# A change to a kernel

A Trainium2 kernel in raw Bass for eight cores. Each change is traced through the code before it is run; then its result is given, and at the end why.

## The inputs

From the reference program:

~~~python
D_MODEL = 1024
BATCH = 16
SEQ = 256
DEPTH = 1
DEC_BATCH = 8
DEC_SEQ = 1024
PAST_LEN = 512
GRID_W = 64
N_DIFF_HEADS = 6
DIFF_HEAD_DIM = 64
DIFF_V_DIM = 2 * DIFF_HEAD_DIM
N_FOURIER_HEADS = 4
FOURIER_HEAD_DIM = 64
D_FOURIER = N_FOURIER_HEADS * FOURIER_HEAD_DIM
D_ATTN = N_DIFF_HEADS * DIFF_V_DIM
D_MIX = D_FOURIER + D_ATTN
D_QK = N_DIFF_HEADS * 2 * DIFF_HEAD_DIM
D_IN = D_FOURIER + 2 * D_QK + D_ATTN
D_FF = 2816
CONV_W = 3
ROPE_THETA = 10000.0
EPS = 1e-6
Q_BLOCK = 128
def setup_inputs(seed: int = 0) -> dict:
    key = jax.random.key(seed)
    ks = jax.random.split(key, 26)
    f32 = jnp.float32
    def nrm(k, shape, s):
        return jax.random.normal(k, shape, f32) * s
    return {
        'x_prompt': nrm(ks[0], (BATCH, SEQ, D_MODEL), 1.0),
        'x_sample': nrm(ks[1], (DEC_BATCH, DEC_SEQ, D_MODEL), 1.0),
        'cache_k': nrm(ks[2], (DEC_BATCH, DEPTH, N_DIFF_HEADS, PAST_LEN, 2, DIFF_HEAD_DIM), 1.0),
        'cache_v': nrm(ks[3], (DEC_BATCH, DEPTH, N_DIFF_HEADS, PAST_LEN, DIFF_V_DIM), 1.0),
        'c': nrm(ks[4], (DEC_BATCH, D_MODEL), 1.0),
        'c_ctx': nrm(ks[5], (D_MODEL,), 1.0),
        'norm1_g': 1.0 + nrm(ks[6], (DEPTH, D_MODEL), 0.02),
        'norm2_g': 1.0 + nrm(ks[7], (DEPTH, D_MODEL), 0.02),
        'w_ada': nrm(ks[8], (DEPTH, D_MODEL, 6 * D_MODEL), 0.5 * D_MODEL ** -0.5),
        'b_ada': nrm(ks[9], (DEPTH, 6 * D_MODEL), 0.02),
        'w_in': nrm(ks[10], (DEPTH, D_MODEL, D_IN), D_MODEL ** -0.5),
        'q_norm_g': 1.0 + nrm(ks[11], (DEPTH, DIFF_HEAD_DIM), 0.02),
        'k_norm_g': 1.0 + nrm(ks[12], (DEPTH, DIFF_HEAD_DIM), 0.02),
        'lam_q1': nrm(ks[13], (DEPTH, DIFF_HEAD_DIM), 0.1),
        'lam_k1': nrm(ks[14], (DEPTH, DIFF_HEAD_DIM), 0.1),
        'lam_q2': nrm(ks[15], (DEPTH, DIFF_HEAD_DIM), 0.1),
        'lam_k2': nrm(ks[16], (DEPTH, DIFF_HEAD_DIM), 0.1),
        'subln_g': 1.0 + nrm(ks[17], (DEPTH, DIFF_V_DIM), 0.02),
        'w_out': nrm(ks[18], (DEPTH, D_MIX, D_MODEL), D_MIX ** -0.5),
        'w_gate': nrm(ks[19], (DEPTH, D_MODEL, D_FF), D_MODEL ** -0.5),
        'w_up': nrm(ks[20], (DEPTH, D_MODEL, D_FF), D_MODEL ** -0.5),
        'conv_w': nrm(ks[21], (DEPTH, CONV_W, D_FF), CONV_W ** -0.5),
        'conv_b': nrm(ks[22], (DEPTH, D_FF), 0.02),
        'w_down': nrm(ks[23], (DEPTH, D_FF, D_MODEL), D_FF ** -0.5),
    }
~~~

## The kernel

This version passes the check below. Parts that the changes do not touch are left out, as marked.

~~~python
import numpy as np
import ml_dtypes
import concourse.bass as bass
import concourse.mybir as mybir
from concourse.bass_utils import run_bass_kernel_spmd
from contextlib import ExitStack
F32 = mybir.dt.float32
BF16 = mybir.dt.bfloat16
AF = mybir.ActivationFunctionType
ALU = mybir.AluOpType
D = 1024
H = 6
DFF = 2816
NFC = DFF // 128
# ... lines 15 to 17 left out
NTOK = 1536
NV = 171
V_BADA, V_N1, V_N2, V_CS, V_CC, V_CW, V_CB, V_QG, V_KG, V_SG = 0, 48, 56, 64, 72, 80, 146, 168, 169, 170
def build_nc():
    nc = bass.Bass("TRN2", target_bir_lowering=False)
    def din(name, shape, dt=F32):
        return nc.dram_tensor(name, list(shape), dt, kind="ExternalInput").ap()
    def dout(name, shape, dt=F32):
        return nc.dram_tensor(name, list(shape), dt, kind="ExternalOutput").ap()
    xT = din("xT", [128, 3, 8, 512])
    ck = din("ck", [128, H, 512])
    cv = din("cv", [128, 4, 768])
# ... lines 30 to 33 left out
    w_out = din("w_out", [128, 8, D])
# ... lines 35 to 43 left out
    nkT = dout("nkT", [128, H, 512])
    nv = dout("nv", [2, H, 256, 128])
    es = ExitStack()
    with es:
        def sb(name, shape, dt=F32):
            return es.enter_context(nc.sbuf_tensor(name, list(shape), dt))
        def sem(name):
            return es.enter_context(nc.semaphore(name))
        ps_all = es.enter_context(nc.psum_tensor("ps_all", [128, 4096], F32))
        def bank(i, n=512, off=0):
# ... lines 54 to 60 stand in the diff
        sT = sb("sT", [128, 8, 2], BF16)
        lam_t = sb("lam_t", [128, 8])
        lamb = sb("lamb", [128, 256])
        epsc = sb("epsc", [128, 1])
        tmp16 = sb("tmp16", [128, 3, 16])
        dftc = sb("dftc", [128, 256], BF16)[:]
# ... lines 67 to 73 stand in the diff
            for s_ in shape[1:]:
                n *= s_
            if dt == F32:
                assert off + 4 * n <= ARENA_BYTES
                ap = arena[:, off // 4: off // 4 + n]
            else:
                assert off + 2 * n <= ARENA_BYTES
                ap = arena[:, off // 4: off // 4 + n // 2].bitcast(BF16)
            if len(shape) == 3:
                ap = ap.rearrange("p (a b) -> p a b", a=shape[1])
            elif len(shape) == 4:
                ap = ap.rearrange("p (a b c) -> p a b c", a=shape[1], b=shape[2])
            return ap
        x = [carve(b * 16384, [128, 8, 512]) for b in range(3)]
        hT = carve(49152, [128, 8, NTOK], BF16)
# ... lines 89 to 132 stand in the diff
        wu_r = [carve(R0 + 67584 + i * 4096 + 2048, [128, 8, 128], BF16) for i in range(NGU)]
        sq2 = [carve(R0 + 92160 + i * 1024, [128, 512], BF16) for i in range(3)]
        rstd2 = [carve(R0 + 95232 + i * 2048, [128, 512]) for i in range(2)]
        xn2 = [carve(R0 + 99328 + i * 2048, [128, 512]) for i in range(2)]
        t1f = [carve(R0 + 104448 + i * 6144, [128, NTOK]) for i in range(2)]
        wd_off = [116736, 122368, 67584 + 16896, 67584, 67584 + 5632, 67584 + 11264, 116736, 122368]
        wd = [carve(R0 + o_, [128, NFC, 128], BF16) for o_ in wd_off]
        neglam = lam_t[:, 5:6]
        sgs = lam_t[:, 6:7]
        d_vec, d_cbf, d_lamb = [sem("d_" + n) for n in ("vec", "cbf", "lamb")]
# ... lines 143 to 146 left out
        d_rope, d_dftc, d_dftp, d_dfts, d_vc, d_wout, d_ck = [
            sem("d_" + n) for n in ("rope", "dftc", "dftp", "dfts", "vc", "wout", "ck")]
# ... lines 149 to 157 left out
        ada_ev = sem("ada_ev")
# ... lines 159 to 180 left out
        v_eva = sem("v_eva")
        v_evd = sem("v_evd")
        v_cast = sem("v_cast")
        fu_mm = sem("fu_mm")
        fu_eva = sem("fu_eva")
        fu_evd = sem("fu_evd")
        f2_mm = sem("f2_mm")
        f2_eva = sem("f2_eva")
        f2_evd = sem("f2_evd")
# ... lines 190 to 205 stand in the diff
        sq2_ok = sem("sq2_ok")
        ss2_mm = sem("ss2_mm")
        ln2_ok = sem("ln2_ok")
# ... lines 209 to 223 left out
        for u, (m, b) in enumerate(order):
            units.append(("q", m, b, u))
            if (m, b) in ((5, 2), (7, 2), (9, 2), (11, 2)):
                units.append(("ada", 2 + (m - 5) // 2))
# ... lines 228 to 232 left out
        def rope_before(u):
            last = [x_ for x_ in range(6, u - 1) if order[x_][1] < 2 and x_ % 2 == u % 2]
            return rope_no(last[-1]) + 1 if last else 0
        def kp_no(u):
# ... lines 237 to 302 stand in the diff
            return (6 * f + i) % 8
        def taps(ap, a, e):
            return ap[:, 1024:1536].rearrange("p (s t) -> p s t", s=2)[:, :, a:e]
        def pe_program(h):
            def ada_part(j, slots, landed, done, bk):
                for qq in range(4):
                    h.wait_ge(landed[qq], done)
                    for c2 in range(2):
                        c = 2 * qq + c2
                        for k in range(8):
                            ins = h.matmul(bank(bk, 2, 2 * c), slots[qq][:, k, c2 * 128:(c2 + 1) * 128], sT[:, k, :], start=(k == 0), stop=(k == 7))
                    ins.then_inc(ada_mm, 1)
            def sumsq1(b):
                h.wait_ge(sq1_ok, 2 * b + 2)
                for k in range(8):
                    ins = h.matmul(bank(b), ones_bf, sq1[:, k, :], start=(k == 0), stop=(k == 7))
                ins.then_inc(ss1_mm, 1)
# ... lines 320 to 326 left out
            for t in range(NU + 4):
# ... lines 328 to 346 left out
                if step[0] == "q":
# ... lines 348 to 358 left out
                    for k in range(8):
                        ins = h.matmul(bank(u % 3), win_slots[g % 3][:, k, mc * 128:(mc + 1) * 128], hT[:, k, b * 512:(b + 1) * 512],
# ... lines 361 to 368 left out
            for i in range(12):
                B6, B7 = (6, 7) if i % 2 == 0 else (3, 4)
# ... lines 371 to 379 left out
                for k in range(8):
                    ins = h.matmul(bank(B7), hT[:, k, i * 128:(i + 1) * 128], win_slots[1][:, k, :], start=(k == 0), stop=(k == 7))
                ins.then_inc(v_mm, 1)
# ... lines 383 to 385 left out
            for i in range(12):
                if i == 3:
                    h.wait_ge(v_eva, 12)
                    h.wait_ge(v_evd, 12)
# ... lines 390 to 393 left out
                for fc in range(2):
                    ins = h.matmul(bank(i % 4, 256, fc * 256), xfT[:, fc, i * 128:(i + 1) * 128], dftc, start=True, stop=True)
                ins.then_inc(fu_mm, 1)
# ... lines 397 to 399 left out
            for n, (fc, tiles, table, ns, tok0, c0, ncol) in enumerate(f2):
# ... lines 401 to 407 left out
                for jl, j in enumerate(tiles):
                    for cs in range(2):
                        ins = h.matmul(bank(n % 4, ncol), u_tok[:, j, fc * 256 + cs * 128: fc * 256 + cs * 128 + 128],
# ... lines 411 to 488 stand in the diff
                b, m = j // 8, j % 8
                if j >= 4:
                    h.wait_ge(x1_ok, j - 3)
                for k in range(8):
                    ins = h.matmul(bank(j % 4), wout[:, k, m * 128:(m + 1) * 128], mixT[:, k, b * 512:(b + 1) * 512],
                                   start=(k == 0), stop=(k == 7))
                ins.then_inc(op_mm, 1)
# ... lines 496 to 499 left out
            def gate_block(f, b):
# ... lines 501 to 510 left out
                for k in range(8):
                    ins = h.matmul(bank(ffn_bank(f, b)), wg_r[f % NGU][:, k, :], hT[:, k, b * 512:(b + 1) * 512], start=(k == 0), stop=(k == 7))
                ins.then_inc(g_mm, 1)
            def up_block(f, b):
# ... lines 515 to 518 left out
                for k in range(8):
                    ins = h.matmul(bank(ffn_bank(f, 3 + b)), wu_r[f % NGU][:, k, :], hT[:, k, b * 512:(b + 1) * 512], start=(k == 0), stop=(k == 7))
# ... lines 521 to 533 left out
            for j in range(24):
# ... lines 535 to 540 left out
                for f in range(NFC):
# ... lines 542 to 545 left out
                    ins = h.matmul(bank(down_bank(j)), wd[d_][:, f, :], uT[:, f, b * 512:(b + 1) * 512], start=(f == 0), stop=(f == NFC - 1))
# ... lines 547 to 549 left out
        def act_program(h):
# ... lines 551 to 559 left out
            def h_odd(b):
# ... lines 561 to 565 left out
                for k in range(5, 8):
                    h.activation(out=hT[:, k, b * 512:(b + 1) * 512], in_=xn[b][:, k, :], func=AF.Identity,
                                 scale=G1[:, k, cnd:cnd + 1], bias=mods[:, 0, k, cnd:cnd + 1]).then_inc(h_a, 1)
# ... lines 569 to 579 left out
            for t in range(NU + 4):
                c_ = q_unit(t - 2)
                if c_ and c_[0] >= 2:
# ... lines 583 to 588 left out
                    h.activation(out=ln_r[r], in_=bank(3 + r), func=AF.Ln, bias=epsc[:]).then_inc(ln_ok, 1)
                    h.wait_ge(ln_ok, v + 1)
                    h.activation(out=ln_r[r], in_=ln_r[r], func=AF.Exp, scale=-0.5).then_inc(rs_ok, 1)
                s_ = q_unit(t - 1)
                if s_:
                    m, b, u = s_
                    h.wait_ge(pj_mm, u + 1)
                    if m < 2:
                        h.activation(out=xfT[:, m, b * 512:(b + 1) * 512], in_=bank(u % 3), func=AF.Copy).then_inc(xf_cp, 1)
                    else:
# ... lines 599 to 601 left out
                        h.activation(out=sq_r[u % 2], in_=bank(u % 3), func=AF.Square).then_inc(sq_ok, 1)
                if c_ and c_[0] >= 2:
                    m, b, u = c_
                    if b < 2:
# ... lines 606 to 608 left out
                        h.activation(out=qnb_r[u % 2], in_=qn_r[u % 2], func=AF.Copy).then_inc(cast_ok, 1)
                    elif m >= 8:
                        h.wait_ge(qn_ok, u - 5)
                        h.activation(out=kT_own[:, m - 8, 1024:1536], in_=kst_r[(m - 8) % 2], func=AF.Copy).then_inc(kc_ok, 1)
            for i in range(12):
# ... lines 614 to 620 stand in the diff
                        h.wait_ge(d_nv[i % 2], 16)
                    h.activation(out=vst_r[i % 2][:, 0:256], in_=bank(B6, 256), func=AF.Copy).then_inc(v_eva, 1)
            h.wait_ge(v_cast, 4)
            h.wait_ge(qk_ok, 24)
            for i in range(0, 12, 2):
                h.wait_ge(fu_mm, i + 1)
                h.activation(out=u_tok[:, i, :], in_=bank(i % 4), func=AF.Copy).then_inc(fu_eva, 1)
            for n, (fc, tiles, table, ns, tok0, c0, ncol) in enumerate(f2):
# ... lines 629 to 689 stand in the diff
                if b == 2:
                    h.wait_ge(xn2_ok, 8)
                h.activation(out=rstd2[b % 2], in_=bank(4 + b % 2), func=AF.Ln, scale=1.0 / D, bias=epsc[:]).then_inc(ln2_ok, 1)
                h.wait_ge(ln2_ok, b + 1)
                h.activation(out=rstd2[b % 2], in_=rstd2[b % 2], func=AF.Exp, scale=-0.5).then_inc(rs2_ok, 1)
            def h2_odd(b, k):
                cnd = 0 if b < 2 else 1
                h.wait_ge(xn2_ok, 8 * b + k + 1)
                h.activation(out=hT[:, k, b * 512:(b + 1) * 512], in_=xn2[k % 2], func=AF.Identity,
                             scale=G2[:, k, cnd:cnd + 1], bias=mods[:, 3, k, cnd:cnd + 1]).then_inc(h2_a, 1)
            for j in range(24):
# ... lines 701 to 704 left out
                h.activation(out=sq2[j % 3], in_=x[b][:, m, :], func=AF.Square).then_inc(sq2_ok, 1)
# ... lines 706 to 725 left out
        def dve_program(h):
# ... lines 727 to 776 left out
            for t in range(NU + 4):
                d = q_unit(t - 4)
                if d and d[0] >= 2 and d[1] < 2:
                    m, b, u = d
                    w = rope_no(u)
                    dst = qT if m < 8 else kT_own
                    hh = m - 2 if m < 8 else m - 8
# ... lines 784 to 786 left out
                    h.tensor_tensor(out=qn_r[r], in0=bank(5), in1=sinT[:, b * 512:(b + 1) * 512], op=ALU.mult).then_inc(t2_ok, 1)
                    h.wait_ge(t2_ok, w + 1)
                    h.tensor_tensor(out=dst[:, hh, b * 512:(b + 1) * 512], in0=t1_r[r], in1=qn_r[r], op=ALU.add).then_inc(qk_ok, 1)
                c_ = q_unit(t - 2)
                if c_ and c_[0] >= 2:
# ... lines 792 to 795 left out
                    if b == 2 and m < 8:
                        h.scalar_tensor_tensor(out=qT[:, m - 2, 1024:1536], in0=bank(u % 3), scalar=gcol, in1=ln_r[r], op0=ALU.mult, op1=ALU.mult).then_inc(qn_ok, 1)
                    elif b == 2:
# ... lines 799 to 801 left out
                        h.scalar_tensor_tensor(out=kst_r[m % 2], in0=bank(u % 3), scalar=gcol, in1=ln_r[r], op0=ALU.mult, op1=ALU.mult).then_inc(qn_ok, 1)
                    else:
                        w = rope_no(u)
                        if rope_before(u) > 0:
                            h.wait_ge(qk_ok, rope_before(u))
                        h.scalar_tensor_tensor(out=qn_r[r], in0=bank(u % 3), scalar=gcol, in1=ln_r[r], op0=ALU.mult, op1=ALU.mult).then_inc(qn_ok, 1)
                        h.wait_ge(qn_ok, u - 5)
# ... lines 809 to 819 stand in the diff
                        h.wait_ge(d_nv[i % 2], 16)
# ... lines 821 to 827 stand in the diff
                h.tensor_copy(out=u_tok[:, i, :], in_=bank(i % 4)).then_inc(fu_evd, 1)
            for n, (fc, tiles, table, ns, tok0, c0, ncol) in enumerate(f2):
# ... lines 830 to 879 stand in the diff
                h.wait_ge(rs2_ok, b + 1)
                if n >= 2 and k % 2 == 1:
                    h.wait_ge(h2_a, n // 2)
                if n >= 2 and k % 2 == 0:
                    h.wait_ge(h2_d, n // 2)
                h.tensor_tensor(out=xn2[k % 2], in0=x[b][:, k, :], in1=rstd2[b % 2], op=ALU.mult).then_inc(xn2_ok, 1)
                if k % 2 == 0:
                    h.wait_ge(xn2_ok, n + 1)
                    h.tensor_scalar(out=hT[:, k, b * 512:(b + 1) * 512], in0=xn2[0], scalar1=G2[:, k, cnd:cnd + 1],
                                    scalar2=mods[:, 3, k, cnd:cnd + 1], op0=ALU.mult, op1=ALU.add).then_inc(h2_d, 1)
            h.wait_ge(s_G, 2)
            for j in range(24):
# ... lines 892 to 894 left out
                h.scalar_tensor_tensor(out=x[b][:, m, :], in0=bank(j % 4), scalar=mods[:, 2, m, cnd:cnd + 1], in1=x[b][:, m, :],
                                       op0=ALU.mult, op1=ALU.add).then_inc(x1_ok, 1)
# ... lines 897 to 901 left out
            for f in range(NFC):
# ... lines 903 to 906 left out
                gs = ps_all[:, g0 * 512:g0 * 512 + 1024]
# ... lines 908 to 919 left out
            for j in range(24):
# ... lines 921 to 923 left out
                h.scalar_tensor_tensor(out=x[b][:, d_, :], in0=bank(down_bank(j)), scalar=mods[:, 5, d_, cnd:cnd + 1], in1=x[b][:, d_, :],
                                       op0=ALU.mult, op1=ALU.add).then_inc(y_ok, 1)
        def pool_program(h):
# ... lines 927 to 933 left out
            def load_win(g):
                if g >= 3:
                    h.wait_ge(pj_mm, last_unit(g - 3) + 1)
                h.dma_start(out=win_slots[g % 3], in_=w_in[g]).then_inc(d_win[g % 3], 16)
# ... lines 938 to 947 left out
            load_win(4)
            load_wa1(4)
            load_wa1(5)
# ... lines 951 to 957 stand in the diff
            h.wait_ge(v_cast, 4)
            h.wait_ge(d_nk[0], 48)
            h.wait_ge(d_nk[1], 48)
            h.wait_ge(kc_ok, 6)
            h.dma_start(out=wout, in_=w_out).then_inc(d_wout, 16)
            def load_gu(f):
                if f >= NGU:
# ... lines 965 to 971 stand in the diff
            for d_ in range(2):
                h.dma_start(out=wd[d_], in_=w_down[d_]).then_inc(d_wd[d_], 16)
            for f in range(NGU, NFC):
# ... lines 975 to 981 left out
        def sp_program(h):
            h.dma_start(out=vec[:], in_=vecT).then_inc(d_vec, 16)
            h.dma_start(out=cbf[:], in_=c_bf).then_inc(d_cbf, 16)
# ... lines 985 to 991 left out
            h.dma_start(out=ropeT, in_=c_rope).then_inc(d_rope, 16)
            h.dma_start(out=dftc, in_=c_dftc).then_inc(d_dftc, 16)
            h.dma_start(out=dftp, in_=c_dftp).then_inc(d_dftp, 16)
            for hh in range(H):
                h.wait_ge(qn_ok, kst_unit(hh) - 5)
                h.dma_start(out=nkT[:, hh, :], in_=kst_r[hh % 2]).then_inc(d_nk[hh % 2], 16)
            for ti in range(4):
                pi, tt = ti // 2, ti % 2
                h.wait_ge(v_eva, 9 + ti)
                h.wait_ge(v_evd, 9 + ti)
                h.dma_start(out=nv[pi, :, tt * 128:(tt + 1) * 128, :].rearrange("h s d -> s h d"),
                            in_=vst_r[ti % 2].rearrange("p (h d) -> p h d", d=128)).then_inc(d_nv[ti % 2], 16)
            h.wait_ge(v_mm, 12)
            h.wait_ge(qk_ok, 24)
            h.dma_start(out=dfts, in_=c_dfts).then_inc(d_dfts, 16)
# ... lines 1007 to 1015 left out
        def kst_unit(hh):
            return order.index((8 + hh, 2))
# ... lines 1018 to 1023 left out
def _consts():
    bf = ml_dtypes.bfloat16
    blk = np.zeros((128, 128), np.float32)
# ... lines 1027 to 1040 stand in the diff
    inv = 10000.0 ** (-np.arange(16) / 16.0)
    half = d // 32
    f = j % 16
# ... lines 1044 to 1048 left out
    rope = np.stack([cosT, sinT], 1).astype(np.float32)
# ... lines 1050 to 1052 left out
    for hh in range(2):
        C[hh * 64:(hh + 1) * 64, hh * 64:(hh + 1) * 64] = np.cos(a)
        Sn[hh * 64:(hh + 1) * 64, hh * 64:(hh + 1) * 64] = np.sin(a)
    dftc = np.concatenate([C, Sn], 1).astype(bf)
    def posdft(n):
# ... lines 1058 to 1061 left out
        return m.reshape(n // 128, 128, 2 * n).transpose(1, 0, 2).astype(bf)
    return dict(c_bf=cbf, c_rope=rope, c_dftc=dftc, c_dfts=posdft(1024), c_dftp=posdft(256))
_CACHE = {}
def _in_maps(inp):
    f = lambda a: np.ascontiguousarray(np.asarray(a, dtype=np.float32))
# ... lines 1067 to 1081 left out
    for i in range(NCORES):
        vt = np.zeros((128, NV), np.float32)
# ... lines 1084 to 1090 left out
        vt[:, V_QG] = np.tile(np.asarray(inp["q_norm_g"][0], np.float32), 2)
        vt[:, V_KG] = np.tile(np.asarray(inp["k_norm_g"][0], np.float32), 2)
# ... lines 1093 to 1114 left out
~~~

## The check

Each version is built for the chip and then run in the instruction-level simulator with its race detector on. The run must end, and the outputs must be finite and agree with the reference within bounds. A version can fail by a data race, a semaphore race, a deadlock, NaN or inf, wrong values, a read of memory that it has not written, or a refusal by the build. The simulator fills memory that was never written with NaN and refuses most reads of bytes that still belong to an earlier tile. The race detector takes semaphore waits and drains, with what follows from them, as order. Queue order serves between TensorE's matmuls and transposes, except in the row-tile case below; on another engine it does not order a compute instruction's write after an earlier compute instruction's read, whatever the distance. It also counts as data races, when nothing orders them, two engines on one PSUM bank and 32-partition quadrant, reads included; two matmuls from different row tiles of one tiling mode into one bank and quadrant; and two Pool instructions in which different Q7 cores both read or both write the same 16 partitions, the cores being counted from each operand's start partition. A wait on an engine's compute instruction covers its earlier compute instructions. Most reads of SBUF or PSUM bytes last written under another tensor's name are refused, padding included.

## Change 1, to the kernel above

~~~diff
--- before.py
+++ after.py
@@ -54,7 +54,7 @@
             return ps_all[:, i * 512 + off: i * 512 + off + n]
         vec = sb("vec", [128, NV])
         cbf = sb("cbf", [128, 4, 128], BF16)
-        blk64, ones_bf, mean128, perm = cbf[:, 0, :], cbf[:, 1, :], cbf[:, 2, :], cbf[:, 3, :]
+        blk64, ones_bf, ident, perm = cbf[:, 0, :], cbf[:, 1, :], cbf[:, 2, :], cbf[:, 3, :]
         mods = sb("mods", [128, 6, 8, 2])
         G1 = sb("G1", [128, 8, 2])
         G2 = sb("G2", [128, 8, 2])
@@ -67,7 +67,7 @@
         dftp = sb("dftp", [128, 2, 512], BF16)[:]
         lamjunk = sb("lamjunk", [128, 128])
         R0 = 73728
-        ARENA_BYTES = R0 + 129024
+        ARENA_BYTES = R0 + 129312
         arena = sb("arena", [128, ARENA_BYTES // 4])
         def carve(off, shape, dt=F32):
             n = 1
@@ -89,44 +89,48 @@
         mixT = hT
         wa0 = [carve(R0 + q * 4096, [128, 8, 256], BF16) for q in range(8)]
         sq1 = carve(R0 + 53248, [128, 8, 512], BF16)
-        xn = [carve(R0 + o_, [128, 8, 512]) for o_ in (36864, 86016, 102400)]
-        rstd1 = [carve(R0 + 118784 + b * 2048, [128, 512]) for b in range(3)]
+        xn = [carve(R0 + o_, [128, 8, 512]) for o_ in (36864, 86304, 102688)]
+        rstd1 = [carve(R0 + 119072 + b * 2048, [128, 512]) for b in range(3)]
         wa1 = [carve(R0 + q * 4096, [128, 8, 256], BF16) for q in range(4)]
-        V_own = carve(R0, [128, 12, 768], BF16)
-        qT = carve(R0 + 18432, [128, 6, NTOK], BF16)
-        kT_own = carve(R0 + 36864, [128, 6, NTOK], BF16)
-        xfT = carve(R0 + 55296, [128, 2, NTOK], BF16)
-        win_slots = [carve(R0 + 61440 + i * 8192, [128, 8, 512], BF16) for i in range(3)]
-        sq_r = [carve(R0 + 86016 + i * 1024, [128, 512], BF16) for i in range(2)]
-        qnb_r = [carve(R0 + 88064 + i * 1024, [128, 512], BF16) for i in range(2)]
-        ln_r = [carve(R0 + 90112 + i * 2048, [128, 512]) for i in range(2)]
-        qn_r = [carve(R0 + 94208 + i * 2048, [128, 512]) for i in range(2)]
-        t1_r = [carve(R0 + 98304 + i * 2048, [128, 512]) for i in range(2)]
-        ropeT = carve(R0 + 102400, [128, 2, 1024])
+        V_own = carve(R0, [128, 12, 6, 130], BF16)
+        qT = carve(R0 + 18720, [128, 6, NTOK], BF16)
+        kT_own = carve(R0 + 37152, [128, 6, NTOK], BF16)
+        xfT = carve(R0 + 55584, [128, 2, NTOK], BF16)
+        win_slots = [carve(R0 + 61728 + i * 8192, [128, 8, 512], BF16) for i in range(3)]
+        sq_r = [carve(R0 + 86304 + i * 1024, [128, 512], BF16) for i in range(2)]
+        qnb_r = [carve(R0 + 88352 + i * 1024, [128, 512], BF16) for i in range(2)]
+        ln_r = [carve(R0 + 90400 + i * 2048, [128, 512]) for i in range(2)]
+        qn_r = [carve(R0 + 94496 + i * 2048, [128, 512]) for i in range(2)]
+        t1_r = [carve(R0 + 98592 + i * 2048, [128, 512]) for i in range(2)]
+        ropeT = carve(R0 + 102688, [128, 2, 1024])
         cosT, sinT = ropeT[:, 0, :], ropeT[:, 1, :]
-        vst_r = [carve(R0 + 112640 + i * 3072, [128, 768]) for i in range(2)]
-        kst_r = [carve(R0 + 118784 + i * 2048, [128, 512]) for i in range(2)]
-        kT_cache = carve(R0 + 122880, [128, 6, 512], BF16)
-        V_cache = carve(R0 + 61440, [128, 4, 768], BF16)
-        dfts = carve(R0 + 67584, [128, 8, 2048], BF16)
-        u_tok = carve(R0 + 100352, [128, 12, 512], BF16)
-        E_r = [carve(R0 + 67584 + i * 2048, [128, 2, 512], BF16) for i in range(3)]
-        o3 = R0 + 73728
-        zcS = [carve(o3 + i * 2048, [128, 512]) for i in range(2)]; o3 += 4096
-        ocS = [carve(o3 + i * 2048, [128, 512]) for i in range(2)]; o3 += 4096
-        ofS = carve(o3, [128, 512]); o3 += 2048
-        osqS = carve(o3, [128, 512], BF16); o3 += 1024
-        olnS = carve(o3, [128, 512]); o3 += 2048
-        oP = o3
-        NPS = 3
-        zcP = [[carve(oP + (c * NPS + s_) * 1024, [128, 256]) for s_ in range(NPS)] for c in range(2)]; oP += 2 * NPS * 1024
-        ocP = [[carve(oP + (c * NPS + s_) * 1024, [128, 256]) for s_ in range(NPS)] for c in range(2)]; oP += 2 * NPS * 1024
-        ofP = [carve(oP + s_ * 1024, [128, 256]) for s_ in range(NPS)]; oP += NPS * 1024
-        oX = R0 + 55296
-        olnP = [carve(oX + s_ * 1024, [128, 256]) for s_ in range(NPS)]
-        osqP = [carve(oX + 3072 + s_ * 512, [128, 256], BF16) for s_ in range(NPS)]
-        wout = carve(R0 + 104448, [128, 8, D], BF16)
-        assert oP <= R0 + 104448
+        vst_r = [carve(R0 + 112928 + i * 3072, [128, 768]) for i in range(2)]
+        kst_r = [carve(R0 + 119072 + i * 2048, [128, 512]) for i in range(2)]
+        kT_cache = carve(R0 + 123168, [128, 6, 512], BF16)
+        V_cache = carve(R0 + 61728, [128, 4, 6, 130], BF16)
+        dfts = carve(R0 + 67968, [128, 8, 2048], BF16)
+        u_tok = carve(R0 + 100736, [128, 12, 512], BF16)
+        NE = 8
+        E_r = [carve(R0 + 67968 + i * 2048, [128, 2, 512], BF16) for i in range(NE)]
+        oS = R0 + 67968 + NE * 2048
+        OS = [carve(oS + i * 4128, [128, 8, 129]) for i in range(2)]
+        oS += 2 * 4128
+        w_r = [carve(oS + i * 2048, [128, 4, 128]) for i in range(2)]
+        oS += 2 * 2048
+        wsq = carve(oS, [128, 4, 128])
+        oS += 2048
+        on_r = [carve(oS + i * 1024, [128, 4, 128], BF16) for i in range(2)]
+        oS += 2 * 1024
+        rz = [carve(oS + i * 128, [128, 8]) for i in range(2)]
+        rho = [carve(oS + i * 128 + 32, [128, 4]) for i in range(2)]
+        rsq = [carve(oS + i * 128 + 48, [128, 4]) for i in range(2)]
+        ssq = [carve(oS + i * 128 + 64, [128, 4]) for i in range(2)]
+        vv = [carve(oS + i * 128 + 80, [128, 4]) for i in range(2)]
+        rs = [carve(oS + i * 128 + 96, [128, 4]) for i in range(2)]
+        tsc = [carve(oS + i * 128 + 112, [128, 4]) for i in range(2)]
+        oS += 256
+        assert oS <= R0 + 104736
+        wout = carve(R0 + 104736, [128, 8, D], BF16)
         uT = carve(R0, [128, NFC, NTOK], BF16)
         NGU = 6
         wg_r = [carve(R0 + 67584 + i * 4096, [128, 8, 128], BF16) for i in range(NGU)]
@@ -190,16 +194,21 @@
         qk_mm = sem("qk_mm")
         e_ok = sem("e_ok")
         av_mm = sem("av_mm")
-        ab_a = sem("ab_a")
-        ab_d = sem("ab_d")
-        fz = sem("fz")
-        fzl = sem("fzl")
-        fo = sem("fo")
-        f_of = sem("f_of")
+        s_ones = sem("s_ones")
+        o_mm = sem("o_mm")
+        o_ev = sem("o_ev")
+        f_rz = sem("f_rz")
+        f_rho = sem("f_rho")
+        f_rsq = sem("f_rsq")
+        f_w = sem("f_w")
         f_sq = sem("f_sq")
-        f_mm = sem("f_mm")
+        f_ss = sem("f_ss")
+        f_vv = sem("f_vv")
         f_ln = sem("f_ln")
         f_rs = sem("f_rs")
+        f_t = sem("f_t")
+        f_on = sem("f_on")
+        f_tr = sem("f_tr")
         f_ok = sem("f_ok")
         op_mm = sem("op_mm")
         x1_ok = sem("x1_ok")
@@ -237,66 +246,60 @@
             return sum(1 for x_ in range(6, u) if order[x_][1] == 2 and order[x_][0] >= 8)
         def last_unit(g):
             return max(u for u in range(42) if order[u][0] // 4 == g)
-        groups = [(hh, 1024 + 256 * p_, 256, p_) for p_ in range(2) for hh in range(H)] \
-            + [(hh, qb * 512, 512, None) for qb in range(2) for hh in range(H)]
+        groups = []
+        for hh in range(H):
+            groups.append(("s", hh, 0))
+            groups.append(("p", hh, 1024))
+        for hh in range(H):
+            groups.append(("s", hh, 512))
+        NG = len(groups)
         aun = []
-        for gi, (hh, q0, nq, p_) in enumerate(groups):
-            nt = 2 if nq == 256 else 12
+        for gi, (kind, hh, q0) in enumerate(groups):
+            nt = 12 if kind == "s" else 2
             for ti in range(nt):
                 aun.append((gi, ti, ti == 0, ti == nt - 1))
         NA = len(aun)
         pairs = [(0, 1), (2, 3)]
-        fin_at = [[] for _ in range(NA + 1)]
-        mean_bank = {}
-        pending = []
-        for u, (gi, ti, first, last) in enumerate(aun):
-            small = groups[gi][2] == 256
-            if last:
-                pending.append([3 if small else 5, "c1", gi])
-                pending.append([4 if small else 5, "c2", gi])
-            for ev in list(pending):
-                if ev not in pending:
-                    continue
-                if ev[0] > 0:
-                    ev[0] -= 1
-                    continue
-                pending.remove(ev)
-                if ev[1] == "c1":
-                    mean_bank[ev[2]] = (6 if gi % 2 == 0 else 4) if small else pairs[(u + 1) % 2][0]
-                fin_at[u].append((ev[1], ev[2]))
-                if not small and ev[1] == "c1":
-                    twin = [e2 for e2 in pending if e2[1] == "c2" and e2[2] == ev[2]][0]
-                    pending.remove(twin)
-                    fin_at[u].append(("c2", ev[2]))
-        for ev in pending:
-            if ev[1] == "c1":
-                mean_bank[ev[2]] = pairs[NA % 2][0]
-            fin_at[NA].append((ev[1], ev[2]))
-        def means_before(t, banks):
-            done = [x[1] for u in range(max(0, t - 2)) for x in fin_at[u] if x[0] == "c1" and mean_bank[x[1]] in banks]
-            return max(done) + 1 if done else 0
-        def fin_bufs(g):
-            if groups[g][2] == 256:
-                s_ = g % NPS
-                return zcP[0][s_], zcP[1][s_], ocP[0][s_], ocP[1][s_], ofP[s_], osqP[s_], olnP[s_]
-            return zcS[0], zcS[1], ocS[0], ocS[1], ofS, osqS, olnS
-        def oz_banks(g):
-            if groups[g][2] == 256:
-                bO, bZ = (4, 5) if g % 2 == 0 else (6, 7)
-                return bank(bO, 256, 0), bank(bO, 256, 256), bank(bZ, 256, 0), bank(bZ, 256, 256)
-            return bank(4), bank(5), bank(6), bank(7)
-        def k_tile(g, ti):
-            hh, q0, nq, p_ = groups[g]
-            j = 8 + 2 * p_ + ti if nq == 256 else ti
-            if nq == 512 and ti >= 8:
+        av_at = []
+        end_step = [0] * NG
+        u_next = 0
+        while u_next < NA:
+            t = len(av_at)
+            here = []
+            while u_next < NA and u_next <= t - 2 and len(here) < (2 if t - u_next > 2 else 1):
+                gi, ti, first, last = aun[u_next]
+                if first and gi > 0 and t < end_step[gi - 1] + 2:
+                    break
+                if last:
+                    end_step[gi] = t
+                here.append(u_next)
+                u_next += 1
+            assert u_next >= min(t, NA) - NE + 2
+            av_at.append(here)
+        NSTEP = len(av_at)
+        LN_AFTER, TR_AFTER = 5, 9
+        ln_at = [min(end_step[g] + LN_AFTER, NA - 1) for g in range(NG)]
+        tr_at = [end_step[g] + TR_AFTER for g in range(NG)]
+        fin_order = sorted([(end_step[g] + 0.5, "ev", g) for g in range(NG)]
+                           + [(end_step[g] + LN_AFTER + 1.5, "on", g) for g in range(NG)]
+                           + [(end_step[g] + TR_AFTER + 0.5, "mix", g) for g in range(NG)])
+        def k_tile(g, ti, p_):
+            kind, hh, q0 = groups[g]
+            if kind == "p":
+                return kT_own[:, hh, 1024 + 256 * p_ + ti * 128: 1024 + 256 * p_ + (ti + 1) * 128]
+            if ti >= 8:
                 return kT_cache[:, hh, (ti - 8) * 128:(ti - 7) * 128]
-            return kT_own[:, hh, j * 128:(j + 1) * 128]
-        def v_tile(g, ti):
-            hh, q0, nq, p_ = groups[g]
-            j = 8 + 2 * p_ + ti if nq == 256 else ti
-            if nq == 512 and ti >= 8:
-                return V_cache[:, ti - 8, hh * 128:(hh + 1) * 128]
-            return V_own[:, j, hh * 128:(hh + 1) * 128]
+            return kT_own[:, hh, ti * 128:(ti + 1) * 128]
+        def v_tile(g, ti, qb):
+            kind, hh, q0 = groups[g]
+            if kind == "p":
+                return V_own[:, 8 + 2 * (qb // 2) + ti, hh, 0:129]
+            if ti >= 8:
+                return V_cache[:, ti - 8, hh, 0:129]
+            return V_own[:, ti, hh, 0:129]
+        def o_region(r):
+            o0 = (4 + r // 3) * 512 + (r % 3) * 129
+            return ps_all[:, o0:o0 + 129]
         f2 = [(fc, [8 + 2 * p_, 9 + 2 * p_], dftp, 256, 1024 + 256 * p_, 0, 256) for p_ in range(2) for fc in range(2)] \
             + [(fc, list(range(8)), dfts, 1024, 0, c0, 512) for fc in range(2) for c0 in (0, 512)]
         def ffn_bank(f, i):
@@ -411,78 +414,62 @@
                                        table[:, jl, cs * ns + c0: cs * ns + c0 + ncol], start=(idx == 0), stop=(idx == 2 * len(tiles) - 1))
                         idx += 1
                 ins.then_inc(f2_mm, 1)
-            def mean_of(g, u):
-                nq = groups[g][2]
-                h.wait_ge(f_sq, g + 1)
-                if mean_bank[g] < 4:
-                    h.wait_ge(e_ok, min(u + 2, NA))
-                else:
-                    h.wait_ge(ab_d, aun[u][0])
-                    if g > 0:
-                        h.wait_ge(f_ln, g)
-                h.matmul(bank(mean_bank[g], nq), mean128, fin_bufs(g)[5], start=True, stop=True).then_inc(f_mm, 1)
+            def transposes(g):
+                h.wait_ge(f_on, g + 1)
+                if g > 0:
+                    h.wait_ge(f_ok, g)
+                for qb in range(4):
+                    ins = h.matmul(bank(7, 128, qb * 128), on_r[g % 2][:, qb, :], ident, start=True, stop=True)
+                ins.then_inc(f_tr, 1)
+            def scores(t):
+                g, ti, first, last = aun[t]
+                kind, hh, q0 = groups[g]
+                pr = pairs[t % 2]
+                if t >= 2:
+                    h.wait_ge(e_ok, t - 1)
+                halves = [(0, 0, 512)] if kind == "s" else [(0, 0, 256), (1, 256, 256)]
+                for p_, c0, n in halves:
+                    kt = k_tile(g, ti, p_)
+                    q = qT[:, hh, q0 + c0:q0 + c0 + n]
+                    h.matmul(bank(pr[0], n, c0), kt[0:64, :], q[0:64, :], start=True, stop=True)
+                    ins = h.matmul(bank(pr[1], n, c0), kt[64:128, :], q[64:128, :], start=True, stop=True)
+                ins.then_inc(qk_mm, 1)
+            def weighted_values(u):
+                g, ti, first, last = aun[u]
+                E = E_r[u % NE]
+                h.wait_ge(e_ok, u + 1)
+                for r in range(8):
+                    if first and g > 0 and r % 3 == 0:
+                        h.wait_ge(o_ev, 3 * (g - 1) + r // 3 + 1)
+                    qb = r % 4
+                    ins = h.matmul(o_region(r), E[:, r // 4, qb * 128:(qb + 1) * 128], v_tile(g, ti, qb),
+                                   start=first and r % 3 == 0, stop=last, skip_group_check=True)
+                    if last and r in (2, 5):
+                        ins.then_inc(o_mm, 1)
+                ins.then_inc(av_mm, 1)
             h.wait_ge(qk_ok, 24)
             h.wait_ge(kc_ok, 6)
             h.wait_ge(d_ck, 16)
             h.wait_ge(f2_eva, 4)
             h.wait_ge(f2_evd, 4)
             h.wait_ge(v_cast, 4)
-            for t in range(NA + 2):
+            h.wait_ge(s_ones, 2)
+            h.wait_ge(d_vc, 16)
+            for t in range(max(NSTEP, tr_at[-1] + 1)):
                 if t < NA:
-                    g, ti, first, last = aun[t]
-                    hh, q0, nq, p_ = groups[g]
-                    pr = pairs[t % 2]
-                    if t >= 2:
-                        h.wait_ge(e_ok, t - 1)
-                    fm = means_before(t, pr)
-                    if fm > 0:
-                        h.wait_ge(f_ln, fm)
-                    kt = k_tile(g, ti)
-                    h.matmul(bank(pr[0], nq), kt[0:64, :], qT[0:64, hh, q0:q0 + nq], start=True, stop=True)
-                    h.matmul(bank(pr[1], nq), kt[64:128, :], qT[64:128, hh, q0:q0 + nq], start=True, stop=True).then_inc(qk_mm, 1)
-                u = t - 2
-                if u < 0:
-                    continue
-                g, ti, first, last = aun[u]
-                hh, q0, nq, p_ = groups[g]
-                if u == 0:
-                    h.wait_ge(d_vc, 16)
-                h.wait_ge(e_ok, u + 1)
-                if first and nq == 256 and g >= 2:
-                    h.wait_ge(ab_d, g - 1)
-                    fm = means_before(u + 2, (4, 6))
-                    if fm > 0:
-                        h.wait_ge(f_ln, fm)
-                if first and nq == 512:
-                    h.wait_ge(ab_d, g)
-                    h.wait_ge(ab_a, g)
-                    fm = means_before(u + 2, (4, 6))
-                    h.wait_ge(f_ln, fm)
-                E = E_r[u % 3]
-                vt = v_tile(g, ti)
-                if nq == 256:
-                    bO, bZ = (4, 5) if g % 2 == 0 else (6, 7)
-                    Ef = E.rearrange("p c n -> p (c n)")[:, 0:512]
-                    h.matmul(bank(bO), vt, Ef, start=first, stop=last)
-                    h.matmul(bank(bZ), ones_bf, Ef, start=first, stop=last).then_inc(av_mm, 1)
-                else:
-                    h.matmul(bank(4), vt, E[:, 0, :], start=first, stop=last)
-                    h.matmul(bank(5), vt, E[:, 1, :], start=first, stop=last)
-                    h.matmul(bank(6), ones_bf, E[:, 0, :], start=first, stop=last)
-                    h.matmul(bank(7), ones_bf, E[:, 1, :], start=first, stop=last).then_inc(av_mm, 1)
-                for what, g2 in fin_at[u]:
-                    if what == "c1":
-                        mean_of(g2, u)
-            for what, g2 in fin_at[NA]:
-                if what == "c1":
-                    mean_of(g2, NA - 1)
+                    scores(t)
+                if t < NSTEP:
+                    for u in av_at[t]:
+                        weighted_values(u)
+                for g in range(NG):
+                    if tr_at[g] == t:
+                        transposes(g)
             def sumsq2(j):
                 h.wait_ge(sq2_ok, j + 1)
                 if j % 8 == 0 and j >= 16:
                     h.wait_ge(ln2_ok, j // 8 - 1)
                 h.matmul(bank(4 + (j // 8) % 2), ones_bf, sq2[j % 3], start=(j % 8 == 0), stop=(j % 8 == 7)).then_inc(ss2_mm, 1)
-            h.wait_ge(f_ok, 24)
-            h.wait_ge(f_ln, 24)
+            h.wait_ge(f_ok, NG)
             h.wait_ge(e_ok, NA)
             h.wait_ge(d_wout, 16)
             for j in range(24):
@@ -614,7 +601,7 @@
                 B6 = 6 if i % 2 == 0 else 3
                 h.wait_ge(v_mm, i + 1)
                 if i < 8:
-                    h.activation(out=V_own[:, i, 0:256], in_=bank(B6, 256), func=AF.Copy).then_inc(v_eva, 1)
+                    h.activation(out=V_own[:, i, 0:2, 0:128], in_=bank(B6, 256).rearrange("p (h d) -> p h d", d=128), func=AF.Copy).then_inc(v_eva, 1)
                 else:
                     if i >= 10:
                         h.wait_ge(v_cast, i - 9)
@@ -629,61 +616,20 @@
                 if n % 2 == 1:
                     h.wait_ge(f2_mm, n + 1)
                     h.activation(out=mixT[:, fc, tok0 + c0: tok0 + c0 + ncol], in_=bank(n % 4, ncol), func=AF.Copy).then_inc(f2_eva, 1)
-            def fin(what, g):
-                nq = groups[g][2]
-                Z0, Z1, O0, O1, OF, OSQ, OLN = fin_bufs(g)
-                if what == "c1":
-                    h.wait_ge(f_of, g + 1)
-                    h.activation(out=OSQ, in_=OF, func=AF.Square).then_inc(f_sq, 1)
-                else:
-                    h.wait_ge(f_mm, g + 1)
-                    h.activation(out=OLN, in_=bank(mean_bank[g], nq), func=AF.Ln, bias=epsc[:]).then_inc(f_ln, 1)
-                    h.wait_ge(f_ln, g + 1)
-                    h.activation(out=OLN, in_=OLN, func=AF.Exp, scale=-0.5).then_inc(f_rs, 1)
-            for t in range(NA + 2):
-                b_ = t - 1
-                if 0 <= b_ < NA:
-                    g, ti, first, last = aun[b_]
-                    nq = groups[g][2]
-                    pr = pairs[b_ % 2]
-                    E = E_r[b_ % 3]
-                    h.wait_ge(qk_mm, b_ + 1)
-                    if b_ >= 3:
-                        h.wait_ge(av_mm, b_ - 2)
-                    Eo = E if nq == 512 else E.rearrange("p c n -> p (c n)")[:, 0:512].rearrange("p (c n) -> p c n", c=2)
-                    h.activation(out=Eo, in_=ps_all[:, pr[0] * 512: pr[0] * 512 + 1024].rearrange("p (c n) -> p c n", c=2)[:, :, 0:nq],
-                                 func=AF.Exp, scale=0.125).then_inc(e_ok, 1)
-                u = t - 2
-                if u < 0:
-                    continue
-                g, ti, first, last = aun[u]
-                nq = groups[g][2]
-                if last:
-                    Z0, Z1, O0, O1, OF, OSQ, OLN = fin_bufs(g)
-                    bO0, bO1, bZ0, bZ1 = oz_banks(g)
-                    h.wait_ge(av_mm, u + 1)
-                    if nq == 256:
-                        if g == 0:
-                            h.wait_ge(f2_mm, 8)
-                        if g >= NPS:
-                            h.wait_ge(f_of, g - NPS + 1)
-                        h.activation(out=Z0, in_=bZ0, func=AF.Ln).then_inc(fzl, 1)
-                        h.activation(out=Z1, in_=bZ1, func=AF.Ln).then_inc(ab_a, 1)
-                        h.wait_ge(fzl, g + 1)
-                        h.activation(out=Z0, in_=Z0, func=AF.Exp, scale=-1.0).then_inc(fz, 1)
-                        h.wait_ge(ab_a, g + 1)
-                        h.activation(out=Z1, in_=Z1, func=AF.Exp, scale=-1.0).then_inc(fz, 1)
-                    else:
-                        if g >= 13:
-                            h.wait_ge(f_of, g)
-                        h.activation(out=Z1, in_=bZ1, func=AF.Ln).then_inc(fzl, 1)
-                        h.activation(out=O0, in_=bO0, func=AF.Copy).then_inc(ab_a, 1)
-                        h.wait_ge(fzl, g + 1)
-                        h.activation(out=Z1, in_=Z1, func=AF.Exp, scale=-1.0).then_inc(fz, 1)
-                for what, g2 in fin_at[u]:
-                    fin(what, g2)
-            for what, g2 in fin_at[NA]:
-                fin(what, g2)
+            for t in range(NA):
+                E = E_r[t % NE]
+                pr = pairs[t % 2]
+                h.wait_ge(qk_mm, t + 1)
+                if t >= NE:
+                    h.wait_ge(av_mm, t - NE + 1)
+                h.activation(out=E.rearrange("p c n -> p (c n)"), in_=ps_all[:, pr[0] * 512: pr[0] * 512 + 1024],
+                             func=AF.Exp, scale=0.125).then_inc(e_ok, 1)
+                for g in range(NG):
+                    if ln_at[g] == t:
+                        h.wait_ge(f_vv, g + 1)
+                        h.activation(out=rs[g % 2], in_=vv[g % 2], func=AF.Ln, scale=1.0 / 128, bias=epsc[:]).then_inc(f_ln, 1)
+                        h.wait_ge(f_ln, g + 1)
+                        h.activation(out=rs[g % 2], in_=rs[g % 2], func=AF.Exp, scale=-0.5).then_inc(f_rs, 1)
             def norm2(b):
                 cnd = 0 if b < 2 else 1
                 h.wait_ge(ss2_mm, 8 * b + 8)
@@ -809,11 +755,13 @@
                         h.tensor_tensor(out=t1_r[r], in0=qn_r[r], in1=cosT[:, b * 512:(b + 1) * 512], op=ALU.mult).then_inc(t1_ok, 1)
                 if t < NU and units[t][0] == "ada":
                     ada_mods(units[t][1], units[t][1])
+            h.wait_ge(ada_ev, 6)
+            h.memset(V_own[:, :, :, 128:129], 1.0).then_inc(s_ones, 1)
             for i in range(12):
                 B7 = 7 if i % 2 == 0 else 4
                 h.wait_ge(v_mm, i + 1)
                 if i < 8:
-                    h.tensor_copy(out=V_own[:, i, 256:768], in_=bank(B7)).then_inc(v_evd, 1)
+                    h.tensor_copy(out=V_own[:, i, 2:6, 0:128], in_=bank(B7).rearrange("p (h d) -> p h d", d=128)).then_inc(v_evd, 1)
                 else:
                     vst = vst_r[i % 2]
                     if i >= 10:
@@ -821,7 +769,8 @@
                     h.tensor_copy(out=vst[:, 256:768], in_=bank(B7)).then_inc(v_evd, 1)
                     h.wait_ge(v_evd, i + 1)
                     h.wait_ge(v_eva, i + 1)
-                    h.tensor_copy(out=V_own[:, i, :], in_=vst).then_inc(v_cast, 1)
+                    h.tensor_copy(out=V_own[:, i, :, 0:128], in_=vst.rearrange("p (h d) -> p h d", d=128)).then_inc(v_cast, 1)
+            h.memset(V_cache[:, :, :, 128:129], 1.0).then_inc(s_ones, 1)
             scale_of(G2, 4, V_N2, 6)
             for i in range(1, 12, 2):
                 h.wait_ge(fu_mm, i + 1)
@@ -830,50 +779,51 @@
                 if n % 2 == 0:
                     h.wait_ge(f2_mm, n + 1)
                     h.tensor_copy(out=mixT[:, fc, tok0 + c0: tok0 + c0 + ncol], in_=bank(n % 4, ncol)).then_inc(f2_evd, 1)
-            def fin2(g):
-                hh, q0, nq, p_ = groups[g]
-                OF, OSQ, OLN = fin_bufs(g)[4:]
+            def evict_and_norm(g):
+                s_ = g % 2
+                u_last = max(u for u in range(NA) if aun[u][0] == g)
+                o = OS[s_]
+                of = o.rearrange("p r d -> p (r d)")
+                h.wait_ge(o_mm, 2 * g + 1)
+                h.tensor_copy(out=of[:, 0:387], in_=bank(4, 387)).then_inc(o_ev, 1)
+                h.wait_ge(o_mm, 2 * g + 2)
+                h.tensor_copy(out=of[:, 387:774], in_=bank(5, 387)).then_inc(o_ev, 1)
+                h.wait_ge(av_mm, u_last + 1)
+                h.tensor_copy(out=of[:, 774:1032], in_=bank(6, 258)).then_inc(o_ev, 1)
+                h.wait_ge(o_ev, 3 * g + 3)
+                h.reciprocal(out=rz[s_].unsqueeze(2), in_=o[:, :, 128:129]).then_inc(f_rz, 1)
+                h.wait_ge(f_rz, g + 1)
+                h.scalar_tensor_tensor(out=rho[s_].unsqueeze(2), in0=o[:, 0:4, 128:129], scalar=neglam, in1=rz[s_][:, 4:8].unsqueeze(2),
+                                       op0=ALU.mult, op1=ALU.mult).then_inc(f_rho, 1)
+                h.tensor_tensor(out=rsq[s_], in0=rz[s_][:, 0:4], in1=rz[s_][:, 0:4], op=ALU.mult).then_inc(f_rsq, 1)
+                h.wait_ge(f_rho, g + 1)
+                for qb in range(4):
+                    h.scalar_tensor_tensor(out=w_r[s_][:, qb, :], in0=o[:, 4 + qb, 0:128], scalar=rho[s_][:, qb:qb + 1], in1=o[:, qb, 0:128],
+                                           op0=ALU.mult, op1=ALU.add).then_inc(f_w, 1)
+                h.wait_ge(f_w, 4 * g + 4)
+                h.tensor_tensor(out=wsq, in0=w_r[s_], in1=w_r[s_], op=ALU.mult).then_inc(f_sq, 1)
+                h.wait_ge(f_sq, g + 1)
+                h.tensor_reduce(out=ssq[s_], in_=wsq, axis=mybir.AxisListType.X, op=ALU.add).then_inc(f_ss, 1)
+                h.wait_ge(f_ss, g + 1)
+                h.wait_ge(f_rsq, g + 1)
+                h.tensor_tensor(out=vv[s_], in0=ssq[s_], in1=rsq[s_], op=ALU.mult).then_inc(f_vv, 1)
+            def scaled(g):
+                s_ = g % 2
                 h.wait_ge(f_rs, g + 1)
-                h.scalar_tensor_tensor(out=mixT[:, 2 + hh, q0:q0 + nq], in0=OF, scalar=sgs, in1=OLN, op0=ALU.mult, op1=ALU.mult).then_inc(f_ok, 1)
-            def own(n):
-                h.wait_ge(fo, n)
-            n_fo = 0
-            n_fz = 0
-            for u in range(NA):
-                g, ti, first, last = aun[u]
-                nq = groups[g][2]
-                if last:
-                    Z0, Z1, O0, O1, OF, OSQ, OLN = fin_bufs(g)
-                    bO0, bO1, bZ0, bZ1 = oz_banks(g)
-                    h.wait_ge(av_mm, u + 1)
-                    if nq == 256:
-                        h.wait_ge(fz, n_fz + 1)
-                        h.tensor_tensor(out=O0, in0=bO0, in1=Z0, op=ALU.mult)
-                        h.wait_ge(fz, n_fz + 2)
-                        h.tensor_tensor(out=O1, in0=bO1, in1=Z1, op=ALU.mult).then_inc(ab_d, 1)
-                        n_fz += 2
-                        h.wait_ge(ab_d, g + 1)
-                    else:
-                        h.tensor_copy(out=Z0, in_=bZ0).then_inc(fo, 1)
-                        h.tensor_copy(out=O1, in_=bO1).then_inc(ab_d, 1)
-                        own(n_fo + 1)
-                        h.reciprocal(out=Z0, in_=Z0).then_inc(fo, 1)
-                        own(n_fo + 2)
-                        h.wait_ge(ab_a, g + 1)
-                        h.tensor_tensor(out=O0, in0=O0, in1=Z0, op=ALU.mult).then_inc(fo, 1)
-                        h.wait_ge(fz, n_fz + 1)
-                        h.wait_ge(ab_d, g + 1)
-                        h.tensor_tensor(out=O1, in0=O1, in1=Z1, op=ALU.mult).then_inc(fo, 1)
-                        n_fz += 1
-                        n_fo += 4
-                        own(n_fo)
-                    h.scalar_tensor_tensor(out=OF, in0=O1, scalar=neglam, in1=O0, op0=ALU.mult, op1=ALU.add).then_inc(f_of, 1)
-                for what, g2 in fin_at[u]:
-                    if what == "c2":
-                        fin2(g2)
-            for what, g2 in fin_at[NA]:
-                if what == "c2":
-                    fin2(g2)
+                h.tensor_tensor(out=tsc[s_], in0=rs[s_], in1=rz[s_][:, 0:4], op=ALU.mult).then_inc(f_t, 1)
+                h.wait_ge(f_t, g + 1)
+                h.tensor_tensor(out=on_r[s_], in0=w_r[s_], in1=tsc[s_].unsqueeze(2).to_broadcast([128, 4, 128]), op=ALU.mult).then_inc(f_on, 1)
+            def to_mix(g):
+                kind, hh, q0 = groups[g]
+                h.wait_ge(f_tr, g + 1)
+                h.tensor_scalar(out=mixT[:, 2 + hh, q0:q0 + 512], in0=bank(7), scalar1=sgs, scalar2=None, op0=ALU.mult).then_inc(f_ok, 1)
+            for key, what, g in fin_order:
+                if what == "ev":
+                    evict_and_norm(g)
+                elif what == "on":
+                    scaled(g)
+                else:
+                    to_mix(g)
             def norm2_chunk(b, k):
                 cnd = 0 if b < 2 else 1
                 n = 8 * b + k
@@ -951,7 +901,7 @@
             h.wait_ge(h_d, 15)
             h.dma_start(out=kT_cache, in_=ck).then_inc(d_ck, 16)
             h.wait_ge(v_mm, 12)
-            h.dma_start(out=V_cache, in_=cv).then_inc(d_vc, 16)
+            h.dma_start(out=V_cache[:, :, :, 0:128], in_=cv.rearrange("p a (h d) -> p a h d", d=128)).then_inc(d_vc, 16)
             h.wait_ge(f2_mm, 8)
             h.wait_ge(d_nv[0], 32)
             h.wait_ge(d_nv[1], 32)
@@ -965,7 +915,7 @@
                     h.wait_ge(u_mm, 3 * (f - NGU) + 3)
                 h.dma_start(out=wg_r[f % NGU], in_=w_gate[f]).then_inc(d_gu[f % NGU], 16)
                 h.dma_start(out=wu_r[f % NGU], in_=w_up[f]).then_inc(d_gu[f % NGU], 16)
-            h.wait_ge(f_ok, 24)
+            h.wait_ge(f_ok, NG)
             for f in range(NGU):
                 load_gu(f)
             h.wait_ge(op_mm, 24)
@@ -1027,14 +977,14 @@
     blk[:64, :64] = 1.0 / 64
     blk[64:, 64:] = 1.0 / 64
     ones = np.ones((128, 128), np.float32)
-    mean = np.full((128, 128), 1.0 / 128, np.float32)
+    ident = np.eye(128, dtype=np.float32)
     p = np.arange(128)
     d = p % 64
     j = d % 32
     partner = p - j + (j + 16) % 32
     perm = np.zeros((128, 128), np.float32)
     perm[partner, p] = 1.0
-    cbf = np.stack([blk, ones, mean, perm], 1).astype(bf)
+    cbf = np.stack([blk, ones, ident, perm], 1).astype(bf)
     t = np.arange(1024)
     row = (t // 64).astype(np.float64)
     col = (t % 64).astype(np.float64)
~~~

### Trace

1. Hunks in order.
- cbf slot 2: `mean128` becomes `ident`.
- `ARENA_BYTES` grows by 288.
- The arena is recarved: V_own and V_cache as [.., 6, 130]; qT to vst_r and kT_cache move by 288, dfts and u_tok by 384; E_r gets 8 slots; OS, w_r, wsq, on_r and small vectors are new.
- Semaphores: s_ones, o_mm, o_ev and new f_* replace ab_*, fz, fo.
- Groups: 12 "s" of 12 units, 6 "p" of 2; schedules av_at, ln_at, tr_at, fin_order.
- PE: `transposes` (bank 7), `scores` (banks 0-3), `weighted_values` (banks 4-6).
- ACT: V eviction view, full-width Exp, Ln/Exp on rs.
- DVE: two ones memsets, V copies, evict_and_norm, scaled, to_mix.
- Pool: strided V_cache DMA, f_ok count NG. Host: identity matrix.

2. Arena total. kT_cache = 123168 + 6·512·2 = 129312, which equals the new limit past R0. The total is 203040 bytes per partition, 288 more. xn[1] 86304..102688, xn[2] ..119072, rstd1 119072..125216: contiguous and disjoint. V_own is 12·6·130·2 = 18720, ending where qT begins. qT ends at 37152, kT_own at 55584, xfT at 61728. These close.

3. Later-phase carves. V_cache is 4·6·130·2 = 6240 bytes, 61728..67968. dfts is 8·2048·2 = 32768 bytes, 67968..100736. u_tok is 12·512·2 = 12288 bytes, 100736..113024. vst_r[0] begins at 112928. The old figures were u_tok 100352..112640 with vst_r at 112640, exactly adjacent. The two moves differ (384 against 288), so u_tok now covers the first 96 bytes of vst_r[0].

4. Which accesses meet there? u_tok row 11 is 100736 + 11·1024 = 112000..113024, so its last 96 bytes lie on vst_r[0] columns 0 to 23. Its writer is DVE: `for i in range(1, 12, 2): h.wait_ge(fu_mm, i + 1)` then `h.tensor_copy(out=u_tok[:, i, :], ...)`, with i = 11. vst_r[0] holds V tiles i = 8 and i = 10. SP reads it whole in `h.dma_start(out=nv[...], in_=vst_r[ti % 2]...)` for ti = 0 and 2, incrementing d_nv[0] to 16 and then 32.

5. Is the second read finished before the DVE write? On DVE the only d_nv[0] wait is `h.wait_ge(d_nv[i % 2], 16)` at i = 10, which proves only ti = 0. The ti = 2 DMA starts after `v_eva` ≥ 11 and `v_evd` ≥ 11, and its completion is d_nv[0] = 32. The printed wait for 32 is Pool's, before the wout load, after `f2_mm` ≥ 8, which is later than u_tok's use. The DVE write waits on fu_mm 12, which comes from PE; PE's printed waits there are v_eva 12 and v_evd 12, which concern evictions into vst, not the outgoing DMA. ACT's `v_cast` 4 and `qk_ok` 24 do not cover the DMA either. Four PE lines in that loop (390 to 393) are left out; under the old layout u_tok and vst_r were disjoint, so nothing printed calls for a d_nv wait there. The DMA page of the Trainium skill says that the ordering available is the DMA's completion semaphore, and nothing printed waits for it on this path. The suspicion does not close: a DMA read and a DVE write of the same 96 bytes are unordered.

6. Other accesses to the overlap. DVE's own cast of i = 10 reads vst_r[0] and is counted by v_cast. ACT's even rows end at row 10, at 112000, short of vst. No further conflict arises from ACT.

7. AV schedule. t = 2 takes unit 0; t = 13 takes unit 11, so end_step[0] = 13. t = 14 is empty, t = 15 takes 12, t = 16 takes 13. t = 18 takes 14 and 15, t = 19 takes 16. Unit 25 runs at 28, units 26 and 27 at 30. From there the lag stays between 3 and 4, so the NE assertion holds. NA = 144 + 12 = 156; unit 155 runs at 158. Exp t needs unit t−8, and scores t needs Exp t−2. The last ln_at is min(163, 155) = 155: ACT issues Exp 155 before it waits f_vv 18, and PE needs nothing later from ACT for units up to 155. No cycle.

8. PSUM. Regions r = 0..2 use 387 columns of bank 4, 3..5 bank 5, 6..7 258 columns of bank 6. `start=first and r % 3 == 0` clears the whole bank's bits once, then r = 1, 2 find clear bits and overwrite, as the PSUM page of the Trainium skill describes. Before reuse, r = 0, 3, 6 wait o_ev 3(g−1)+1, +2, +3. DVE reads bank 4 after o_mm 2g+1, bank 5 after 2g+2, bank 6 after av_mm. Row tile 0 writes only pr[0] and row tile 64 only pr[1]. Bank 7 alternates through f_tr and f_ok. All closed.

9. Two-slot buffers on DVE. ev(g) rewrites OS, rz, w_r last used by g−2. The reads of OS end before the f_w wait. w_r's last read, into on_r, is covered by f_on, transposes and the f_tr wait in to_mix(g−2). Its key end+9.5 precedes ev(g), since ends two groups apart differ by at least 12 (13 to 28, 16 to 30). vv and ssq are covered by f_rs, and ACT's rewrite of rs by f_vv. wsq is covered by f_ss. Closed.

10. Layout and algebra. For "p", qb//2 picks the prompt in both scores columns and v_tile. Column 128 is written by the memsets; PE waits s_ones 2 and d_vc 16; column 129 is never read. The V_cache memset follows DVE's v_mm 12 wait, so win_slots[0] is free. w = O0 + neglam·(Z0/Z1)·O1, scaled by rs/Z0, is the old combination; vv includes 1/Z0². `on.T @ ident` gives [d, q] as mixT needs. Operands are legal: GpSimd touches no PSUM, and each DVE op has at most one PSUM input.

11. Weighing. The schedules, banks and values close. One fault stands: u_tok row 11 overlaps vst_r[0] by 96 bytes, and the nv DMA of ti = 2 has no printed ordering before the DVE write. The missing order does not depend on timing, so the race detector is expected to report it during the Fourier stage, before attention starts. A data race is forecast.

Verdict before the run: it fails with a data race (chance of passing: 5 in 100).

### Result

The version failed with a data race.

~~~text
RaceCondition: Single-core race (core 0)
WRITE(arena) without proper synchronization with prior op READ(arena) that updates d_nv0 to 32, but this WRITE only waited on d_nv0 >= 16. The prior op is SDMA packets on HWDGE queue of SP (qSPDynamicHW) engines 0,1,2,3,4,5,6,7,8,9,10,11,12,13,14,15 (#17 on engine 0).
Prior Instruction I-75 :  SP DMACopy out=[dt.float32@nv_set+196608:[[128, 128], [32768, 6], [1, 128]]] in=[dt.float32@arena_set+46664:[[50760, 128], [128, 6], [1, 128]]] queue=qSPDynamicHW mode=Copy oob_is_err=True cce_op=AluOpType.bypass single_packet=False ant_dge_precooked=True  update:S[d_nv0]+=16
Current Instruction I-7467 : DVE TensorCopy out=[dt.bfloat16@arena_set+92864:[[101520, 128], [1, 512]]] in=[dt.float32@ps_all_set+1536:[[4096, 128], [1, 512]]]  update:S[fu_evd]++1
~~~

## Why change 1 failed

Another version passed the same check. Against the failing version:

~~~diff
--- before.py
+++ after.py
@@ -67,7 +67,7 @@
         dftp = sb("dftp", [128, 2, 512], BF16)[:]
         lamjunk = sb("lamjunk", [128, 128])
         R0 = 73728
-        ARENA_BYTES = R0 + 129312
+        ARENA_BYTES = R0 + 129408
         arena = sb("arena", [128, ARENA_BYTES // 4])
         def carve(off, shape, dt=F32):
             n = 1
@@ -104,9 +104,9 @@
         t1_r = [carve(R0 + 98592 + i * 2048, [128, 512]) for i in range(2)]
         ropeT = carve(R0 + 102688, [128, 2, 1024])
         cosT, sinT = ropeT[:, 0, :], ropeT[:, 1, :]
-        vst_r = [carve(R0 + 112928 + i * 3072, [128, 768]) for i in range(2)]
-        kst_r = [carve(R0 + 119072 + i * 2048, [128, 512]) for i in range(2)]
-        kT_cache = carve(R0 + 123168, [128, 6, 512], BF16)
+        vst_r = [carve(R0 + 113024 + i * 3072, [128, 768]) for i in range(2)]
+        kst_r = [carve(R0 + 119168 + i * 2048, [128, 512]) for i in range(2)]
+        kT_cache = carve(R0 + 123264, [128, 6, 512], BF16)
         V_cache = carve(R0 + 61728, [128, 4, 6, 130], BF16)
         dfts = carve(R0 + 67968, [128, 8, 2048], BF16)
         u_tok = carve(R0 + 100736, [128, 12, 512], BF16)
~~~

The arena was recarved with two different shifts. `u_tok = carve(R0 + 100736, [128, 12, 512], BF16)` spans 12·512·2 = 12288 bytes and ends at 113024, while `vst_r` was moved by only 288, to 112928. Row 11 of u_tok (112000..113024) therefore covers the first 96 bytes of `vst_r[0]`.

The message shows both ends. The read starts at fp32 element 46664, byte 186656 = 73728 + 112928. The write starts at bf16 element 92864, byte 185728 = 73728 + 112000, and runs 1024 bytes. The reader is the SP DMA of `vst_r[0]` for ti = 2, which raises d_nv[0] to 32. The writer is the DVE copy of bank 3 (i = 11). DVE had waited only for `h.wait_ge(d_nv[i % 2], 16)`, which covers ti = 0.

The passing kernel had u_tok end at 100352 + 12288 = 112640, exactly where vst_r began, so no wait was needed. The repair moves vst_r to 113024 and with it kst_r and kT_cache, and enlarges the arena by 96 bytes. The overlap is gone, which cures the fault.

The rule of order is the message's, and the DMA page agrees: only the full completion count shows that a DMA is done. A chip is exposed too: a late DMA would send u_tok bytes out in nv (not run).

The trace in hindsight. The forecast was right. Step 3 decided it by adding up u_tok's end against `vst_r`; steps 4 and 5 named the very pair and the values 16 and 32 that the message prints. Step 5 left PE lines 390 to 393 open as unseen; the result settles that nothing there orders the DMA before the write.

To carry over. When hand-carved buffers in one arena are shifted by different amounts, recompute each end against the next live start, across phases too; where they now overlap, look for a wait on the earlier buffer's last DMA.
